# A change to a kernel

A Trainium2 kernel in Tile for eight cores. Each change is traced through the code before it is run; then its result is given, and at the end why.

## The inputs

From the reference program:

~~~python
D_MODEL = 1024
BATCH = 1
SEQ = 256
DEPTH = 2
N_A_LAYERS = DEPTH // 2
N_B_LAYERS = DEPTH - N_A_LAYERS
EPS = 1e-6
GLA_HEADS = 4
GLA_QK_TOT = D_MODEL // 2
GLA_V_TOT = D_MODEL
GLA_DK = GLA_QK_TOT // GLA_HEADS
GLA_DV = GLA_V_TOT // GLA_HEADS
GLA_GATE_RANK = 16
GLA_TAU = 16.0
GLA_CHUNK = 64
GLA_SPLITS = [GLA_QK_TOT, 2 * GLA_QK_TOT, 2 * GLA_QK_TOT + GLA_V_TOT, 2 * GLA_QK_TOT + 2 * GLA_V_TOT]
GLA_IN_TOT = 2 * GLA_QK_TOT + 2 * GLA_V_TOT + GLA_GATE_RANK
FOX_HD = 64
FOX_HEADS = D_MODEL // FOX_HD
FOX_BLOCK = 128
KV_SPLITS = [D_MODEL, 2 * D_MODEL]
KV_TOT = 2 * D_MODEL + FOX_HEADS
PEER_HEADS = 8
PEER_KEYS = 128
PEER_N = PEER_KEYS * PEER_KEYS
PEER_TOPK = 16
PEER_DHALF = 128
PEER_DQ = 2 * PEER_DHALF
PEER_CHUNK = 128
kernel_name = "yoco_gla_fox_peer_hybrid"
_drawn_inputs = setup_float32
def setup_float32(seed: int = 0) -> dict:
    key = jax.random.key(0)
    ks = jax.random.split(key, 20)
    f32 = jnp.float32
    D = D_MODEL
    nrm = lambda k, shp, sc: jax.random.normal(k, shp, f32) * sc
    return {
        'x': nrm(ks[0], (BATCH, SEQ, D), 1.0),
        'norm_mix': 1.0 + nrm(ks[1], (DEPTH, D), 0.02),
        'norm_ffn': 1.0 + nrm(ks[2], (DEPTH, D), 0.02),
        'gla_w_in': nrm(ks[3], (N_A_LAYERS, D, GLA_IN_TOT), D ** -0.5),
        'gla_w_g2': nrm(ks[4], (N_A_LAYERS, GLA_GATE_RANK, GLA_QK_TOT), GLA_GATE_RANK ** -0.5),
        'gla_b_g': nrm(ks[5], (N_A_LAYERS, GLA_QK_TOT), 0.5),
        'gla_norm_o': 1.0 + nrm(ks[6], (N_A_LAYERS, GLA_V_TOT), 0.02),
        'gla_w_o': nrm(ks[7], (N_A_LAYERS, GLA_V_TOT, D), 0.5 * GLA_V_TOT ** -0.5),
        'kv_norm': 1.0 + nrm(ks[8], (D,), 0.02),
        'kv_w': nrm(ks[9], (D, KV_TOT), D ** -0.5),
        'fox_b_f': jax.random.uniform(ks[10], (FOX_HEADS,), f32, 1.0, 4.0),
        'fox_w_q': nrm(ks[11], (N_B_LAYERS, D, D), D ** -0.5),
        'fox_w_o': nrm(ks[12], (N_B_LAYERS, D, D), 0.5 * D ** -0.5),
        'peer_w_q': nrm(ks[13], (DEPTH, D, PEER_HEADS * PEER_DQ), D ** -0.5),
        'peer_sub_keys': nrm(ks[14], (DEPTH, PEER_HEADS, 2, PEER_KEYS, PEER_DHALF), PEER_DHALF ** -0.5),
        'peer_u': nrm(ks[15], (DEPTH, PEER_N, D), D ** -0.5),
        'peer_v': nrm(ks[16], (DEPTH, PEER_N, D), PEER_HEADS ** -0.5),
        'norm_final': 1.0 + nrm(ks[17], (D,), 0.02),
    }
def setup_float32(seed=0):
    import zlib
    import numpy as np
    out = dict(_drawn_inputs(seed))
    spreads = {}
    factors = {'kv_norm': 4.488, 'norm_final': 2.874}
    for name, (base, spread) in spreads.items():
        noise = np.random.default_rng([zlib.crc32(name.encode()), seed]).standard_normal(out[name].shape)
        drawn = base * np.exp(spread * noise) if base else spread * noise
        out[name] = __import__('jax').numpy.asarray(drawn.astype(out[name].dtype))
    for name, factor in factors.items():
        out[name] = (out[name] * factor).astype(out[name].dtype)
    return out
def setup_inputs():
    return {k: jnp.asarray(v).astype(jnp.bfloat16) for k, v in setup_float32(0).items()}
~~~

## The kernel

This version passes the check below. Parts that the changes do not touch are left out, as marked.

~~~python
from contextlib import ExitStack
from concourse import mybir
import concourse.bass as bass
BF = mybir.dt.bfloat16
F32 = mybir.dt.float32
HF = mybir.dt.float16
I32 = mybir.dt.int32
ALU = mybir.AluOpType
AF = mybir.ActivationFunctionType
AX = mybir.AxisListType
GROUP = [list(range(8))]
SP = ("core_a", "core_b", "hbm")
HEAD = ("core_a", "core_b")
EPS = 1e-6
LOGEXP = "natural_log_exp_and_others"
GELU = "gelu_and_others"
DEPTH = 3
def input_shard_spec():
    return {
        "peer_u": (None, SP, None),
        "peer_v": (None, SP, None),
        "peer_w_q": (None, None, SP),
        "peer_sub_keys": (None, SP, None, None, None),
        "gla_w_g2": (None, None, HEAD),
        "gla_b_g": (None, HEAD),
        "gla_norm_o": (None, SP),
        "gla_w_o": (None, None, SP),
        "fox_w_o": (None, None, SP),
        "fox_w_q": (None, None, SP),
        "fox_b_f": (SP,),
    }
SWITCH = 6.0
PE_COL, PE_TICK, PE_BUSY = 0.00052, 3.413, 3060
LOOK = 0.5
class Op:
    def __init__(self, eng, cost, run, reads, writes, seq, table=None):
        self.eng, self.cost, self.run, self.seq, self.table = eng, cost, run, seq, table
        self.reads, self.writes = reads, writes
        self.deps, self.succs, self.gates = set(), set(), []
        self.extra = 0.0
        self.result = None
        self.alts = None
        self.xfer, self.paced = 0.0, False
def region(ap):
    t, dims = ap.tensor, [list(d) for d in ap.ap]
    size = mybir.dt.size(ap.dtype)
    pitch = dims[0][0]
    if pitch <= 0:
        return (t.name, 0, 1 << 30, 0, 128)
    lo = (ap.offset % pitch) * size
    span = sum((n - 1) * st for st, n in dims[1:] if st > 0)
    p0 = ap.offset // pitch
    return (t.name, lo, lo + (span + 1) * size, p0, p0 + dims[0][1])
def overlap(a, b):
    return a[1] < b[2] and b[1] < a[2] and a[3] < b[4] and b[3] < a[4]
class Recorder:
    ENGINES = {"tensor": "PE", "vector": "DVE", "scalar": "ACT", "gpsimd": "Pool", "sync": "SP"}
    LAT = 0.2
    def __init__(self, tc):
        self.tc, self.real, self.ops, self.open = tc, tc.nc, [], None
        self.tiles = {}
        for attr, name in self.ENGINES.items():
            setattr(self, attr, Proxy(self, attr, name))
    def tile(self, t, tag, bufs):
        self.tiles[t.name] = (tag, bufs)
        return t
    def add(self, eng, cost, run, reads, writes, table=None, extra=0.0, gates=()):
        op = Op(eng, cost, run, reads, writes, len(self.ops), table)
        op.extra, op.gates = extra, list(gates)
        if self.open is not None:
            self.open.append(op)
        else:
            self.ops.append(op)
        return op
    def group(self):
        return Group(self)
    def after(self, op, *earlier):
        op.gates += [e for e in earlier if e is not None]
    def either(self, make):
        keep, self.open = self.open, []
        make("DVE")
        make("ACT")
        (a, b), self.open = self.open, keep
        op = self.add("DVE", a.cost, a.run, a.reads, a.writes)
        op.alts = {"DVE": (a.cost, a.run), "ACT": (b.cost, b.run)}
        return op
    def link(self):
        last = {}
# ... lines 89 to 102 left out
    def schedule(self):
# ... lines 104 to 120 left out
        for op in self.ops:
            op.ready = 0.0
            if not waiting[op] and op.eng != "SP":
                for e in op.alts or (op.eng,):
                    avail[e].append(op)
        order, table, spi = [], "E", 0
        columns, flying, wire = {}, [], 0.0
        def start_of(op):
            at = op.ready
            need = {}
            for t in tiles_of[op]:
                if t not in held:
                    need.setdefault(self.tiles[t][0], []).append(t)
            for tag, ts in need.items():
                if len(free[tag]) < len(ts):
                    return None
                at = max(at, sorted(free[tag])[len(ts) - 1])
            return at
        while len(order) < len(self.ops):
            best = None
            for e in engines:
                if e == "SP":
                    cand = [sp[spi]] if spi < len(sp) and not waiting[sp[spi]] else []
                else:
                    cand = avail[e]
# ... lines 146 to 203 left out
            for x in op.succs:
                x.ready = max(x.ready, done + (self.LAT if x.eng != op.eng else 0.07))
                waiting[x] -= 1
                if not waiting[x] and x.eng != "SP":
                    for e in x.alts or (x.eng,):
                        avail[e].append(x)
        order.sort(key=lambda op: (op.start, op.seq))
        return order
    def issue(self):
        E = mybir.EngineType
        order = self.schedule()
        with self.tc.manual_schedule(engines={E.PE, E.Activation, E.DVE, E.Pool, E.SP}):
            for op in order:
                if op.load:
                    self.real.scalar.preload_act_table_set(LOGEXP if op.load == "E" else GELU)
                op.result = op.run()
class Group:
    def __init__(self, rec):
        self.rec = rec
    def __enter__(self):
        self.rec.open = []
        return self
    def __exit__(self, *exc):
        parts, self.rec.open = self.rec.open, None
        reads = sum((p.reads for p in parts), [])
        writes = sum((p.writes for p in parts), [])
        self.op = self.rec.add(parts[0].eng, sum(p.cost for p in parts), lambda: [p.run() for p in parts][-1], reads, writes)
class Proxy:
    def __init__(self, rec, attr, name):
        self.rec, self.attr, self.name = rec, attr, name
    def __getattr__(self, method):
        eng = getattr(self.rec.real, self.attr)
        def call(*args, **kw):
            out = kw["out"] if "out" in kw else args[0]
            outs = [out] + ([kw["accum_out"]] if kw.get("accum_out") is not None else [])
            ins = [a for a in list(args) + list(kw.values()) if isinstance(a, bass.AP) and not any(a is o for o in outs)]
            func = next((a for a in args if isinstance(a, AF)), None)
            table = "E" if func in (AF.Exp, AF.Ln) else "G" if func in (AF.Gelu, AF.Tanh) else None
            return self.rec.add(self.name, cost_of(self.name, method, out, ins), lambda: getattr(eng, method)(*args, **kw), [region(a) for a in ins], [region(o) for o in outs], table)
        return call
def cost_of(eng, method, out, ins):
# ... lines 245 to 255 left out
    if eng == "Pool":
        return 0.5 if n == 1 else 0.08 + 0.0014 * n
    if method in ("tensor_scalar", "tensor_copy") and n > 128 and mybir.dt.size(out.dtype) == 2 and all(mybir.dt.size(a.dtype) == 2 for a in wide):
        return 0.12 + n * 0.00053
    if method == "reciprocal":
        return 0.07 + 0.006 * n
    if method == "tensor_tensor_scan":
        return 0.07 + 0.0021 * n
    return 0.06 + n * (0.00053 if half and n > 128 else 0.00105)
def in_psum(ap):
    return "PS" in str(ap.space)
class Kernel:
    def __init__(self, tc, ins, out, ctx):
        self.tc, self.nc, self.ins, self.out = tc, Recorder(tc), ins, out
        self.cst = ctx.enter_context(tc.sbuf_pool(name="cst", bufs=1))
        self.wts = ctx.enter_context(tc.sbuf_pool(name="wts", bufs=1))
        self.act = ctx.enter_context(tc.sbuf_pool(name="act", bufs=1))
        self.ps = ctx.enter_context(tc.psum_pool(name="ps", bufs=1))
        self.bulk, self.gate, self.paced, self.pe_last, self.block = [], None, False, None, {}
        self.res, self.ht, self.w, self.gr, self.bs, self.rb, self.rc, self.rx, self.og, self.hnp = [{} for _ in range(10)]
    def bank(self, name):
        return self.nc.tile(self.ps.tile([128, 512], F32, name=name, tag="bank", bufs=6), "bank", 6)
    def tbank(self, name, dt=HF):
        return self.nc.tile(self.ps.tile([128, 1024], dt, name=name, tag="tbank", bufs=2), "tbank", 2)
    def sb(self, shape, dt, name, tag=None, bufs=None):
        return self.nc.tile(self.act.tile(shape, dt, name=name, tag=tag or name, bufs=bufs), tag or name, bufs or 1)
    def t5(self, name, shape=None, dt=F32):
        return self.sb(shape or [128, 128], dt, name, tag="t5", bufs=16)
    def copy(self, dst, src, scale=None):
        def make(eng):
            if eng == "ACT":
                self.nc.scalar.activation(dst, src, AF.Copy, **({} if scale is None else {"scale": scale}))
            elif scale is None:
                self.nc.vector.tensor_copy(dst, src)
            else:
                self.nc.vector.tensor_scalar(dst, src, scale, None, ALU.mult)
        return self.nc.either(make)
    def open_block(self, name):
        blk = {"out": {}, "slot": {}}
        for hf in range(2):
            for kind in ("a0", "a1", "a2"):
                blk["out"][kind, hf] = self.sb([128, 8, 128], HF, f"{name}{kind}{hf}", tag="ag", bufs=8)
            blk["out"]["rx", hf] = self.sb([128, 3, 16], HF, f"{name}rx{hf}", tag="rx", bufs=2)
            blk["out"]["gr", hf] = self.sb([128, 8, 16, 16], HF, f"{name}gr{hf}", tag="gr", bufs=2)
            blk["out"]["vr", hf] = self.sb([128, 8, 128], HF, f"{name}vr{hf}", tag="vr", bufs=2)
        outs = [t[:] for t in blk["out"].values()]
        blk["slot"] = {k: i for i, k in enumerate(blk["out"])}
        def run():
            blk["cm"] = self.tc.collective(replica_groups=GROUP, shared_outs=outs, sems=len(outs))
            blk["cc"] = blk["cm"].__enter__()
        blk["open"] = self.nc.add("Pool", 0.3, run, [], [region(o) for o in outs], extra=1.5)
        self.nc.after(blk["open"], *self.block.get("sent", {}).values())
        blk["sent"], blk["left"] = {}, len(outs)
        self.block = blk
    def exchange(self, kind, hf, in_, **kw):
        blk = self.block
        out = blk["out"][kind, hf]
        def run():
            cc = blk["cc"]
            sem = cc.sems[blk["slot"][kind, hf]]
            inc = cc.remote_dma_broadcast_einops(out[:], in_, remote_sem=sem, **kw)
            cc.wait_inc(sem, inc, acquire=[out[:]])
            blk["left"] -= 1
            if not blk["left"]:
                blk["cm"].__exit__(None, None, None)
        src = region(in_)
        op = self.nc.add("Pool", 0.2, run, [src], [region(out[:])], extra=1.2 + 0.75 * (src[2] - src[1]) * (8 if "repeat" in kw else 1) / 2048)
        self.nc.after(op, blk["open"])
        if hf:
            self.nc.after(op, blk["sent"][kind, 0])
        blk["sent"][kind, hf] = op
        return out
    def gather(self, kind, src, hf):
        return self.exchange(kind, hf, src, repeat="R p f -> S p R f")
    def setup(self):
        nc, cst = self.nc, self.cst
        g = nc.gpsimd
        self.ident = cst.tile([128, 128], BF, name="ident")
        g.memset(self.ident[:], 1.0)
        g.affine_select(out=self.ident[:], in_=self.ident[:], pattern=[[-1, 128]], compare_op=ALU.is_equal, fill=0.0, base=0, channel_multiplier=1)
        self.ident16 = cst.tile([128, 128], HF, name="ident16")
        nc.vector.tensor_copy(self.ident16[:], self.ident[:])
        self.identf = cst.tile([128, 128], F32, name="identf")
        nc.vector.tensor_copy(self.identf[:], self.ident[:])
        self.ones16 = cst.tile([128, 128], HF, name="ones16")
        nc.vector.memset(self.ones16[:], 1.0)
        self.onesb = cst.tile([128, 1], BF, name="onesb")
        nc.vector.memset(self.onesb[:], 1.0 / 1024)
        self.onesf = cst.tile([128, 128], F32, name="onesf")
        nc.vector.memset(self.onesf[:], 1.0)
        self.mhalf = cst.tile([128, 1], F32, name="mhalf")
        nc.vector.memset(self.mhalf[:], -0.5)
        self.eps = cst.tile([128, 1], F32, name="eps")
        nc.vector.memset(self.eps[:], EPS)
        self.m01 = cst.tile([128, 128], BF, name="m01")
        g.memset(self.m01[:], 1.0)
        g.affine_select(out=self.m01[:], in_=self.m01[:], pattern=[[1, 128]], compare_op=ALU.is_ge, fill=0.0, base=0, channel_multiplier=-1)
        self.mneg = cst.tile([128, 128], BF, name="mneg")
        g.memset(self.mneg[:], 0.0)
        g.affine_select(out=self.mneg[:], in_=self.mneg[:], pattern=[[-1, 128]], compare_op=ALU.is_ge, fill=-1e30, base=0, channel_multiplier=1)
        self.iota_i = cst.tile([128, 256], I32, name="iota_i")
        g.iota(self.iota_i[:], pattern=[[0, 2], [1, 128]], base=0, channel_multiplier=0)
        self.iota_b = cst.tile([128, 128, 8], HF, name="iota_b")
        g.iota(self.iota_b[:], pattern=[[1, 128], [0, 8]], base=0, channel_multiplier=0, allow_small_or_imprecise_dtypes=True)
        self.sel = cst.tile([2, 2, 128], BF, name="sel")
        g.memset(self.sel[:], 1.0)
        g.affine_select(out=self.sel[:], in_=self.sel[:], pattern=[[-1, 2], [0, 128]], compare_op=ALU.is_equal, fill=0.0, base=0, channel_multiplier=1)
    def load(self, shape, src, name, pool=None, eng=None, tag=None, bufs=None, slow=False):
        pool = pool or self.wts
        t = self.nc.tile(pool.tile(shape, BF, name=name, tag=tag or name, bufs=bufs), tag or name, bufs or 1)
        self.dma(t[:], src, slow)
        return t
    def dma(self, dst, src, slow=False):
        r = region(dst)
        size = (r[2] - r[1]) * (r[4] - r[3])
        gates, self.gate = ([self.gate] if self.gate is not None else []), None
        paced = self.paced
        def run():
            inst = self.nc.real.sync.dma_start(out=dst, in_=src)
            info = mybir.DependencyInfo(mybir.DependencyClass.Sync, mybir.DependencyReason.DATA)
            for g in gates:
                self.tc.add_manual_dep(inst.ins, g.result.ins.name, info, reason="gate")
            if paced and len(self.bulk) >= DEPTH:
                self.tc.add_manual_dep(inst.ins, self.bulk[-DEPTH].ins.name, info, reason="pace")
            self.bulk.append(inst)
            return inst
        op = self.nc.add("SP", 0.37, run, [], [r], extra=2.0, gates=gates)
        op.xfer = size / (180e3 if slow else 330e3)
        op.paced = paced
    def kp(self, ap):
        return ap.rearrange("(k p) e -> p k e", p=128)
    def load_first(self):
        nc, ins = self.nc, self.ins
        xr = ins["x"][0].rearrange("(t p) d -> p t d", p=128)
        self.x = [self.load([128, 1024], xr[:, t, :], f"x{t}", pool=self.act, tag="big2", bufs=6) for t in range(2)]
        self.nr = [self.cst.tile([n, 128], BF, name=f"nrow{i}") for i, n in enumerate((16, 26))]
        self.dma(self.nr[0][:], ins["norm_mix"].rearrange("l (k p) -> (l k) p", p=128))
# ... lines 393 to 396 left out
        self.wl = self.load([128, 8, 16], self.kp(w[:, 3072:3088]), "wl")
        self.wk = self.load([128, 8, 128], self.kp(w[:, bass.ds(hd * 128 + 512, 128)]), "wk", slow=True)
        self.wg2 = self.load([16, 128], ins["gla_w_g2"][0], "wg2")
        self.wq = self.load([128, 8, 128], self.kp(w[:, bass.ds(hd * 128, 128)]), "wq", slow=True)
        self.dma(self.nr[1][24:25, :], ins["gla_b_g"][:, :])
        self.dma(self.nr[1][25:26, :], ins["gla_norm_o"][:, :])
        self.dma(self.nr[1][0:16, :], ins["norm_ffn"].rearrange("l (k p) -> (l k) p", p=128))
        self.dma(self.nr[1][16:24, :], ins["kv_norm"].rearrange("(k p) -> k p", p=128))
        self.wv = self.wts.tile([128, 8, 2, 128], BF, name="wv")
        self.dma(self.wv[:, :, 0, :], self.kp(w[:, bass.ds(pid * 128 + 1024, 128)]))
        self.dma(self.wv[:, :, 1, :], self.kp(w[:, bass.ds(hd * 512 + 1152 - pid * 128, 128)]))
        self.wr = self.load([128, 8, 128], self.kp(w[:, bass.ds(pid * 128 + 2048, 128)]), "wr", slow=True)
        self.u, self.v, self.wpq, self.sk, self.kt, self.wq16 = {}, {}, {}, {}, {}, {}
        self.u[0], self.v[0] = [], []
        self.paced = True
        self.load_u(0, range(4))
        self.xsl = self.load([128, 2, 128], xr[:, :, bass.ds(pid * 128, 128)], "xsl", pool=self.act)
        self.wo = {0: self.load([128, 8, 128], self.kp(ins["gla_w_o"][0]), "wo0", slow=True)}
        self.load_u(0, range(4, 8))
        self.load_route(0)
        self.load_u(0, range(8, 16))
    def load_second(self):
        nc, ins, pid = self.nc, self.ins, self.pid
        kv = ins["kv_w"]
        self.u[1], self.v[1] = [], []
        self.ff = self.load([128, 8, 2], self.kp(kv[:, bass.ds(pid * 2 + 2048, 2)]), "ff")
        self.fk = self.load([128, 8, 128], self.kp(kv[:, bass.ds(pid * 128, 128)]), "fk", slow=True, tag="wk")
        self.fq = self.load([128, 8, 128], self.kp(ins["fox_w_q"][0]), "fq", slow=True, tag="wq")
        self.fv = self.load([128, 8, 128], self.kp(kv[:, bass.ds(pid * 128 + 1024, 128)]), "fv", slow=True, tag="wr")
        bf = self.cst.tile([2, 1], BF, name="bf")
        self.dma(bf[:], ins["fox_b_f"].rearrange("(e o) -> e o", o=1))
        self.bff = self.cst.tile([2, 1], F32, name="bff")
        nc.vector.tensor_copy(self.bff[:], bf[:])
        self.wo[1] = self.load([128, 8, 128], self.kp(ins["fox_w_o"][0]), "wo1", slow=True, tag="wo0")
        self.gfin = self.cst.tile([128, 1024], BF, name="gfin")
        self.dma(self.gfin[:], ins["norm_final"][:].partition_broadcast(128))
        self.load_route(1)
        self.load_u(1, range(16))
    def load_u(self, layer, which):
        u = self.ins["peer_u"][layer].rearrange("(i p) d -> p i d", p=128)
        self.u[layer] += [self.load([128, 1024], u[:, i, :], f"u{layer}_{i}", tag="uv", bufs=22) for i in which]
    def load_v(self, layer):
        v = self.ins["peer_v"][layer].rearrange("(i p) d -> p i d", p=128)
        self.v[layer] = [self.load([128, 1024], v[:, i, :], f"v{layer}_{i}", tag="uv", bufs=22) for i in range(16)]
    def load_route(self, layer):
        self.wpq[layer] = self.load([128, 8, 256], self.kp(self.ins["peer_w_q"][layer]), f"wpq{layer}", tag="wpq", bufs=1)
        self.sk[layer] = self.load([128, 2, 128], self.ins["peer_sub_keys"][layer, 0].rearrange("c n d -> n c d"), f"sk{layer}", tag="sk", bufs=2)
    def prep_norms(self):
        self.nv = self.cst.tile([128, 42], BF, name="nv")
        self.nvf = self.cst.tile([128, 42], F32, name="nvf")
        for i, (lo, n) in enumerate(((0, 16), (16, 26))):
            tb = self.nc.tile(self.ps.tile([128, 1024], BF, name=f"tnv{i}", tag="bank", bufs=6), "bank", 6)
            self.nc.tensor.transpose(tb[:, 0:n], self.nr[i][:], self.ident[0:n, 0:n])
            self.nc.vector.tensor_copy(self.nv[:, lo:lo + n], tb[:, 0:n])
            self.nc.vector.tensor_copy(self.nvf[:, lo:lo + n], tb[:, 0:n])
    def fold(self, w, gi):
        n = w.shape[2]
        out = w[:].bitcast(HF)
        self.nc.gpsimd.tensor_tensor(out, w[:], self.nv[:, gi:gi + 8].unsqueeze(2).to_broadcast([128, 8, n]), ALU.mult)
        return out
    def prep_u(self, layer, gi):
        nc = self.nc
        ut = self.wts.tile([128, 8, 2048], HF, name=f"ut{layer}", tag="ut")
        self.ut = ut
        for q in range(2):
            for k in range(8):
                tb = self.tbank(f"tu{layer}_{q}_{k}", BF)
                with nc.group():
                  for e in range(8):
                    i = 8 * q + e
                    nc.tensor.transpose(tb[:, 128 * e:128 * e + 128], self.u[layer][i][:, 128 * k:128 * k + 128], self.ident[:])
                dst, g = ut[:, k, 1024 * q:1024 * q + 1024], self.nvf[:, gi + k:gi + k + 1]
                self.copy(dst, tb[:], g)
    def fold16(self, w, gi):
        out = w[:].bitcast(HF)
        for k in range(8):
            self.copy(out[:, k, :], w[:, k, :], self.nvf[:, gi + k:gi + k + 1])
        return out
    def prep_keys(self, layer):
        nc = self.nc
        tb = self.tbank(f"tk{layer}", BF)
        for c in range(2):
            nc.tensor.transpose(tb[:, 128 * c:128 * c + 128], self.sk[layer][:, c, :], self.ident[:])
        kt = self.sb([128, 2, 128], BF, f"kt{layer}", tag="kt", bufs=2)
        self.copy(kt[:].rearrange("p c n -> p (c n)"), tb[:, 0:256])
        self.kt[layer] = kt
    def proj(self, ps, w, h):
        with self.nc.group():
            for k in range(8):
                self.nc.tensor.matmul(ps, lhsT=w(k), rhs=h[:, k, :], start=k == 0, stop=k == 7)
    def stats(self, ht, name, key):
        nc = self.nc
        sq = self.sb([128, 8, 128], BF, "sq" + name, tag="big2", bufs=6)
        nc.scalar.activation(sq[:], ht[:], AF.Square)
        pn = self.bank("pn" + name)
        with nc.group():
          for k in range(8):
            nc.tensor.matmul(pn[:, 128:129], lhsT=sq[:, k, :], rhs=self.onesb[:], start=k == 0, stop=k == 7)
        v = self.sb([128, 1], F32, "rv" + name, tag="rv", bufs=2)
        rc = self.sb([128, 1], F32, "rc" + name, tag="rc", bufs=4)
        nc.scalar.activation(v[:], pn[:, 128:129], AF.Identity, bias=self.eps[:])
        nc.gpsimd.tensor_tensor(rc[:], v[:], self.mhalf[:], ALU.pow)
        self.rc[key] = rc
        dg = self.sb([128, 128], HF, "dg" + name, tag="dg", bufs=2)
        nc.vector.tensor_scalar(dg[:], self.ident16[:], rc[:], None, ALU.mult)
        nc.tensor.matmul(pn[:, 0:128], lhsT=self.ones16[:], rhs=dg[:], start=True, stop=True)
        rb = self.sb([128, 128], HF, "rb" + name, tag="rb", bufs=3)
        self.copy(rb[:], pn[:, 0:128])
        self.rb[key] = rb
    def input_norm(self):
        nc = self.nc
        ss = self.sb([128, 2], F32, "ss_x")
        rs = self.sb([128, 2], F32, "rs_x")
        raw, hns = [], []
# ... lines 511 to 516 left out
            hr = self.sb([128, 8, 128], HF, f"hr{t}", tag="big2", bufs=6)
            nc.vector.tensor_tensor(hr[:], tb[:].rearrange("p (k t) -> p k t", k=8), g, ALU.mult)
            raw.append(hr)
            junk = self.sb([128, 1024], BF, f"junk{t}", tag="big2", bufs=6)
# ... lines 521 to 530 left out
            hn = self.sb([128, 8, 128], HF, f"hn0_{t}", tag="big2", bufs=6)
# ... lines 532 to 534 left out
    def input_res(self):
        nc = self.nc
        tb = self.tbank("txs", BF)
        for t in range(2):
            nc.tensor.transpose(tb[:, 128 * t:128 * t + 128], self.xsl[:, t, :], self.ident[:])
            self.res[t] = self.sb([128, 128], F32, f"res0_{t}", tag="res", bufs=4)
            nc.vector.tensor_copy(self.res[t][:], tb[:, 128 * t:128 * t + 128])
    def gla(self, raw, hns):
        nc = self.nc
        V, S, PE = nc.vector, nc.scalar, nc.tensor
# ... lines 545 to 601 left out
        po = [self.bank(f"po{h}") for h in R2]
# ... lines 603 to 622 left out
            ob = self.sb([128, 128], HF, f"ob{h}", tag="ob", bufs=4)
            V.tensor_tensor(ob[:], sr[h][:], ro[h][:], ALU.mult)
            self.og[h] = self.gather("a0", ob[:], h)
    def out_proj(self, og, layer, hf):
        pw = self.bank(f"pw{layer}{hf}")
        self.proj(pw[:, 0:128], lambda k: self.wo[layer][:, k, :], og)
        self.ht[hf] = self.add_residual(pw[:, 0:128], f"m{layer}{hf}", hf)
    def add_residual(self, ps, name, hf, gather=True):
        nc = self.nc
        res = self.sb([128, 128], F32, "res" + name, tag="res", bufs=4)
        hb = self.sb([128, 128], HF, "hb" + name, tag="hb", bufs=3)
        self.last_hb = nc.vector.tensor_tensor(hb[:], ps, self.res[hf][:], ALU.add)
        nc.vector.tensor_tensor(res[:], ps, self.res[hf][:], ALU.add)
        self.res[hf] = res
        if not gather:
            return hb
        return self.gather("a1" if name[0] == "m" else "a2", hb[:], hf)
    def route(self, layer, hf, ht):
        nc = self.nc
        V, S = nc.vector, nc.scalar
        n = f"{layer}{hf}"
        T = lambda shape, dt, name: self.sb(shape, dt, name + n, tag="r" + name, bufs=2)
# ... lines 645 to 673 left out
        def pairs(o, a, b):
            yield o[:, 0:16], a[:, 0:1].to_broadcast([128, 16]), b
            yield o[:, 16:31], a[:, 1:16], b[:, 0:1].to_broadcast([128, 15])
            for lo, na, nb, at in ((1, 3, 7, 31), (4, 4, 2, 52)):
                yield o[:, at:at + na * nb].rearrange("p (a b) -> p a b", a=na), a[:, lo:lo + na].unsqueeze(2).to_broadcast([128, na, nb]), b[:, 1:1 + nb].unsqueeze(1).to_broadcast([128, na, nb])
# ... lines 679 to 692 left out
    def gates(self, layer, hf):
        nc = self.nc
        V, S = nc.vector, nc.scalar
        n = f"{layer}{hf}"
        T = lambda shape, dt, name: self.sb(shape, dt, name + n, tag="r" + name, bufs=2)
# ... lines 698 to 709 left out
        z = T([128, 1], F32, "z")
        V.tensor_scalar(dd[:], th[:], -1.0, 1.0, ALU.mult, ALU.add)
        V.reciprocal(dd[:], dd[:])
        V.scalar_tensor_tensor(ge[:], th[:], 1.0, dd[:], ALU.add, ALU.mult, accum_out=z[:])
        V.reciprocal(z[:], z[:])
        V.tensor_scalar(rt[:, 2, :], ge[:], z[:], None, ALU.mult)
        tr = self.tbank("trt" + n)
        nc.tensor.transpose(tr[0:48, 0:128], rt[:].rearrange("p q k -> p (q k)"), self.ident16[:])
        rs = T([48, 128], HF, "rs")
        self.copy(rs[:], tr[0:48, 0:128])
        self.rx[hf] = self.exchange("rx", hf, rs[:], rearrange="R (q k) (S t) -> S (R k) q t", sizes={"q": 3, "k": 16, "S": 8, "R": 8})
    def gate_matrix(self, layer, hf):
        nc = self.nc
        V, S = nc.vector, nc.scalar
# ... lines 724 to 726 left out
        for q in range(2):
            sl = slice(8 * q, 8 * q + 8)
            bc = lambda r: rx[:, r, sl].unsqueeze(1).to_broadcast([128, 128, 8])
            jo = self.sb([128, 128, 8], HF, f"jo{n}{q}", tag="jo", bufs=3)
            io = self.sb([128, 128, 8], HF, f"io{n}{q}", tag="io", bufs=3)
            V.tensor_tensor(io[:], self.iota_b[:], bc(0), ALU.is_equal)
            V.tensor_tensor(jo[:], self.iota_b[:], bc(1), ALU.is_equal)
            V.tensor_tensor(io[:], io[:], bc(2), ALU.mult)
            for b in range(2):
                pg = self.bank(f"pg{n}_{q}{b}")
                with nc.group():
                  for tt in range(4):
                    t = 4 * b + tt
                    nc.tensor.matmul(pg[:, 128 * tt:128 * tt + 128], lhsT=jo[:, :, t], rhs=io[:, :, t], start=True, stop=True)
                t0 = 8 * q + 4 * b
                self.copy(gs[:, :, :, t0:t0 + 4].rearrange("p s i t -> p t s i"), pg[:].rearrange("p (t s i) -> p t s i", t=4, s=8))
        self.gr[hf] = self.exchange("gr", hf, gs[:], rearrange="R p S i t -> S p R i t")
    def normed(self, layer, hf):
        self.hnp[hf] = self.sb([128, 8, 128], HF, f"hnp{layer}{hf}", tag="hnp", bufs=2)
        self.nc.vector.tensor_tensor(self.hnp[hf][:], self.ht[hf][:], self.rb[hf][:].unsqueeze(1).to_broadcast([128, 8, 128]), ALU.mult)
    def hidden(self, layer, hf):
        w = self.sb([128, 16, 128], HF, f"w{layer}{hf}", tag="w", bufs=2)
        self.w[hf] = w
        nc = self.nc
        for b in range(4):
            ph = self.bank(f"ph{layer}{hf}_{b}")
            for e in range(4):
                i = 4 * b + e
                self.proj(ph[:, 128 * e:128 * e + 128], lambda k: self.ut[:, k, 128 * i:128 * i + 128], self.hnp[hf])
                nc.after(nc.ops[-1], self.pe_last)
                self.pe_last = nc.ops[-1]
            self.nc.scalar.activation(w[:, 4 * b:4 * b + 4, :].rearrange("p a b -> p (a b)"), ph[:], AF.Gelu)
    def experts_out(self, layer, hf):
        nc = self.nc
        gr = self.gr[hf]
        w = self.w[hf]
        for q in range(4):
            wv = w[:, 4 * q:4 * q + 4, :].rearrange("p i (r t) -> p r i t", r=8)
            nc.vector.tensor_tensor(wv, wv, gr[:, :, 4 * q:4 * q + 4, :], ALU.mult)
        po = [self.bank(f"pvo{layer}{hf}_{b}") for b in range(2)]
        for i in range(16):
            with nc.group() as grp:
              for b in range(2):
                nc.tensor.matmul(po[b][:], lhsT=w[:, i, :], rhs=self.v[layer][i][:, 512 * b:512 * b + 512], start=i == 0, stop=i == 15)
            nc.after(grp.op, self.pe_last)
            self.pe_last = grp.op
        vo = self.sb([128, 8, 128], HF, f"vo{layer}{hf}", tag="big2", bufs=6)
        for b in range(2):
            self.copy(vo[:, 4 * b:4 * b + 4, :].rearrange("p a b -> p (a b)"), po[b][:])
        vr = self.exchange("vr", hf, vo[:], rearrange="R p S f -> S p R f")
        pr = self.bank(f"prs{layer}{hf}")
        with nc.group():
            for r in range(8):
                if layer == 0:
                    nc.tensor.matmul(pr[:, 0:128], lhsT=vr[:, r, :], rhs=self.ident16[:], start=r == 0, stop=r == 7)
                else:
                    nc.tensor.matmul(pr[:, 0:128], lhsT=self.ident16[:], rhs=vr[:, r, :], start=r == 0, stop=False)
            if layer:
                nc.tensor.matmul(pr[:, 0:128], lhsT=self.res[hf][:], rhs=self.identf[:], start=False, stop=True)
        if layer == 0:
            self.ht[hf] = self.add_residual(pr[:, 0:128], f"p{layer}{hf}", hf)
        else:
            ft = self.sb([128, 128], HF, f"ft{hf}", tag="ob", bufs=4)
            nc.vector.tensor_copy(ft[:], pr[:, 0:128])
            self.ht[hf] = self.gather("a2", ft[:], hf)
    def fox(self, hf, ht):
        nc = self.nc
        V, S = nc.vector, nc.scalar
        n = str(hf)
        self.stats(ht, "f" + n, hf)
        pf = self.bank("pf" + n)
        self.proj(pf[0:2, 384:512], lambda k: self.ff[:, k, :], ht)
        self.proj(pf[:, 0:128], lambda k: self.fk[:, k, :], ht)
        self.proj(pf[:, 128:256], lambda k: self.fq[:, k, :], ht)
        rb, rc = self.rb[hf], self.rc[hf]
        with nc.group():
          for k in range(8):
            nc.tensor.matmul(pf[:, 256:384], lhsT=ht[:, k, :], rhs=self.fv[:, k, :], start=k == 0, stop=k == 7)
        z, az, mz, c = [self.t5(x + n, [2, 128]) for x in ("fz", "faz", "fmz", "fc")]
        V.tensor_tensor(z[:], pf[0:2, 384:512], rb[0:2, :], ALU.mult)
        S.activation(az[:], z[:], AF.Abs, bias=self.bff[:])
        V.tensor_scalar(mz[:], z[:], self.bff[:], 0.0, ALU.add, ALU.min)
        S.activation(az[:], az[:], AF.Exp, scale=-1.0)
        S.activation(az[:], az[:], AF.Ln, bias=1.0)
        if hf == 0:
            self.fch = self.sb([2, 256], BF, "fch")
            self.fcl = self.sb([2, 256], BF, "fcl")
            self.fkb = self.sb([128, 256], HF, "fkb")
            self.fvb = self.sb([128, 2, 128], HF, "fvb")
            self.fcl_last = self.sb([2, 1], F32, "fclast")
        kb, vb, ch, cl = self.fkb, self.fvb, self.fch, self.fcl
        sl = slice(128 * hf, 128 * hf + 128)
        V.tensor_tensor_scan(c[:], mz[:], az[:], self.fcl_last[:] if hf else 0.0, ALU.add, ALU.subtract)
        if hf == 0:
            V.tensor_copy(self.fcl_last[:], c[:, 127:128])
        V.tensor_scalar(ch[:, sl], c[:], -1.0, None, ALU.mult)
        V.scalar_tensor_tensor(cl[:, sl], c[:], -1.0, ch[:, sl], ALU.mult, ALU.subtract)
        qb = self.sb([128, 128], HF, "fqb" + n, tag="fqb", bufs=2)
        V.tensor_tensor(kb[:, sl], pf[:, 0:128], rb[:], ALU.mult)
        V.scalar_tensor_tensor(qb[:], pf[:, 128:256], 0.125, rb[:], ALU.mult, ALU.mult)
        S.activation(vb[:, hf, :], pf[:, 256:384], AF.Copy, scale=rc[:])
        nk = 128 * (hf + 1)
        mx = self.sb([128, 2], F32, "fmx" + n, tag="fmx", bufs=2)
        s = [self.bank(f"fs{n}{h}")[:, 0:nk] for h in range(2)]
        for h in range(2):
            d = s[h]
            r = slice(64 * h, 64 * h + 64)
            with nc.group():
                nc.tensor.matmul(d, lhsT=qb[r, :], rhs=kb[r, 0:nk], start=True, stop=False)
                nc.tensor.matmul(d, lhsT=self.sel[:, h, :], rhs=ch[:, 0:nk], start=False, stop=False)
                nc.tensor.matmul(d, lhsT=self.sel[:, h, :], rhs=cl[:, 0:nk], start=False, stop=False)
                nc.tensor.matmul(d[:, nk - 128:nk], lhsT=self.ident[:], rhs=self.mneg[:], start=False, stop=True)
        for h in range(2):
            V.tensor_reduce(mx[:, h:h + 1], s[h], axis=AX.X, op=ALU.max)
        V.tensor_scalar(mx[:], mx[:], -1.0, None, ALU.mult)
        p = self.sb([128, 2, nk], HF, "fp" + n)
        sm = self.sb([128, 2], F32, "fsm" + n, tag="fsm", bufs=2)
        for h in range(2):
            S.activation(p[:, h, :], s[h], AF.Exp, bias=mx[:, h:h + 1], accum_out=sm[:, h:h + 1])
        V.reciprocal(sm[:], sm[:])
        tb = self.tbank("ftb" + n)
        pT = self.sb([128, 2, nk], HF, "fpT" + n)
        for h in range(2):
            V.tensor_scalar(p[:, h, :], p[:, h, :], sm[:, h:h + 1], None, ALU.mult)
            for b in range(hf + 1):
                nc.tensor.transpose(tb[:, nk * h + 128 * b:nk * h + 128 * b + 128], p[:, h, 128 * b:128 * b + 128], self.ident16[:])
        V.tensor_copy(pT[:].rearrange("p a b -> p (a b)"), tb[:, 0:2 * nk])
        po = self.bank("fpo" + n)
        for h in range(2):
            with nc.group():
              for b in range(hf + 1):
                nc.tensor.matmul(po[64 * h:64 * h + 64, 0:128], lhsT=vb[:, b, 64 * h:64 * h + 64], rhs=pT[:, h, 128 * b:128 * b + 128], start=b == 0, stop=b == hf)
        ob = self.sb([128, 128], HF, "fob" + n, tag="ob", bufs=4)
        V.tensor_copy(ob[:], po[:, 0:128])
        self.og[hf] = self.gather("a0", ob[:], hf)
    def store(self, dst, src):
        self.nc.add("SP", 0.4, lambda: self.nc.real.sync.dma_start(out=dst, in_=src), [region(src)], [], extra=2.0)
    def final(self, hf):
        nc = self.nc
        n = str(hf)
        fa = self.ht[hf]
        ss = self.sb([128, 2], F32, "ss_f" + n)
        junk = self.sb([128, 8, 128], BF, "junkf" + n, tag="big2", bufs=6)
        nc.scalar.activation(junk[:], fa[:], AF.Square, scale=1.0 / 32, accum_out=ss[:, 0:1])
        nc.vector.tensor_scalar(ss[:, 0:1], ss[:, 0:1], EPS, None, ALU.add)
        nc.gpsimd.tensor_tensor(ss[:, 1:2], ss[:, 0:1], self.mhalf[:], ALU.pow)
        o = self.sb([128, 1024], BF, "ofin" + n, tag="big2", bufs=6)
        for h in range(2):
            sl = slice(512 * h, 512 * h + 512)
            nc.vector.scalar_tensor_tensor(o[:, sl], fa[:].rearrange("p r d -> p (r d)")[:, sl], ss[:, 1:2], self.gfin[:, sl], ALU.mult, ALU.mult)
            self.store(self.out[0, 128 * hf:128 * hf + 128, sl], o[:, sl])
    def peer(self, layer):
        for hf in range(2):
            self.stats(self.ht[hf], f"p{layer}{hf}", hf)
            self.route(layer, hf, self.ht[hf])
            self.normed(layer, hf)
            self.gates(layer, hf)
        self.pe_last = None
        for hf in range(2):
            self.gate_matrix(layer, hf)
        for hf in range(2):
            self.hidden(layer, hf)
        for hf in range(2):
            self.experts_out(layer, hf)
    def run(self):
        nc = self.nc
        nc.real.scalar.preload_act_table_set(LOGEXP)
        self.load_first()
        self.setup()
        self.open_block("l0")
        self.prep_norms()
        self.gla(*self.input_norm())
        self.input_res()
        self.wq16[0] = self.fold16(self.wpq[0], 16)
        self.prep_keys(0)
        self.prep_u(0, 16)
        for hf in range(2):
            self.out_proj(self.og[hf], 0, hf)
        self.gate = self.last_hb
        self.load_v(0)
        self.load_second()
        self.peer(0)
        self.ff = self.fold(self.ff, 32)
        self.fk = self.fold16(self.fk, 32)
        self.fq = self.fold16(self.fq, 8)
        self.fv = self.fold16(self.fv, 32)
        self.wq16[1] = self.fold16(self.wpq[1], 24)
        self.prep_keys(1)
        self.prep_u(1, 24)
        self.open_block("l1")
        for hf in range(2):
            self.fox(hf, self.ht[hf])
        for hf in range(2):
            self.out_proj(self.og[hf], 1, hf)
        self.gate = self.last_hb
        self.load_v(1)
        self.peer(1)
        for hf in range(2):
            self.final(hf)
        nc.issue()
def kernel(tc, ins, outs):
    with ExitStack() as ctx:
        Kernel(tc, ins, outs[0], ctx).run()
~~~

## The check

Each version is built for the chip and then run in the instruction-level simulator with its race detector on. The run must end, and the outputs must be finite and agree with the reference within bounds. A version can fail by a data race, a semaphore race, a deadlock, NaN or inf, wrong values, a read of memory that it has not written, or a refusal by the build. The simulator fills memory that was never written with NaN and refuses most reads of bytes that still belong to an earlier tile. Tile gives a tile its slot at its first write; tiles of one tag take their slots in the order in which the code first writes them, while other ready work may be reordered; a deadlock over slots is found when the kernel is built.

## Change 1, to the kernel above

~~~diff
--- before.py
+++ after.py
@@ -28,6 +28,7 @@
         "fox_w_o": (None, None, SP),
         "fox_w_q": (None, None, SP),
         "fox_b_f": (SP,),
+        "norm_final": (SP,),
     }
 SWITCH = 6.0
 PE_COL, PE_TICK, PE_BUSY = 0.00052, 3.413, 3060
@@ -294,10 +295,15 @@
         blk = {"out": {}, "slot": {}}
         for hf in range(2):
             for kind in ("a0", "a1", "a2"):
-                blk["out"][kind, hf] = self.sb([128, 8, 128], HF, f"{name}{kind}{hf}", tag="ag", bufs=8)
+                if (name, kind) == ("l1", "a2"):
+                    blk["out"][kind, hf] = self.sb([128, 8, 65], F32, f"{name}{kind}{hf}", tag="fa", bufs=2)
+                else:
+                    blk["out"][kind, hf] = self.sb([128, 8, 128], HF, f"{name}{kind}{hf}", tag="ag", bufs=6)
             blk["out"]["rx", hf] = self.sb([128, 3, 16], HF, f"{name}rx{hf}", tag="rx", bufs=2)
             blk["out"]["gr", hf] = self.sb([128, 8, 16, 16], HF, f"{name}gr{hf}", tag="gr", bufs=2)
-            blk["out"]["vr", hf] = self.sb([128, 8, 128], HF, f"{name}vr{hf}", tag="vr", bufs=2)
+        blk["out"]["vr", 0] = self.sb([128, 8, 128], HF, f"{name}vr0", tag="vr0")
+        blk["out"]["vr", 1] = self.sb([128, 8, 64], HF, f"{name}vr1", tag="vr1")
+        blk["out"]["vs", 1] = self.sb([128, 8, 64], HF, f"{name}vs1", tag="vs1")
         outs = [t[:] for t in blk["out"].values()]
         blk["slot"] = {k: i for i, k in enumerate(blk["out"])}
         def run():
@@ -322,7 +328,7 @@
         op = self.nc.add("Pool", 0.2, run, [src], [region(out[:])], extra=1.2 + 0.75 * (src[2] - src[1]) * (8 if "repeat" in kw else 1) / 2048)
         self.nc.after(op, blk["open"])
         if hf:
-            self.nc.after(op, blk["sent"][kind, 0])
+            self.nc.after(op, blk["sent"].get((kind, 0)))
         blk["sent"][kind, hf] = op
         return out
     def gather(self, kind, src, hf):
@@ -428,7 +434,7 @@
         self.bff = self.cst.tile([2, 1], F32, name="bff")
         nc.vector.tensor_copy(self.bff[:], bf[:])
         self.wo[1] = self.load([128, 8, 128], self.kp(ins["fox_w_o"][0]), "wo1", slow=True, tag="wo0")
-        self.gfin = self.cst.tile([128, 1024], BF, name="gfin")
+        self.gfin = self.cst.tile([128, 128], BF, name="gfin")
         self.dma(self.gfin[:], ins["norm_final"][:].partition_broadcast(128))
         self.load_route(1)
         self.load_u(1, range(16))
@@ -454,19 +460,19 @@
         out = w[:].bitcast(HF)
         self.nc.gpsimd.tensor_tensor(out, w[:], self.nv[:, gi:gi + 8].unsqueeze(2).to_broadcast([128, 8, n]), ALU.mult)
         return out
-    def prep_u(self, layer, gi):
-        nc = self.nc
-        ut = self.wts.tile([128, 8, 2048], HF, name=f"ut{layer}", tag="ut")
+    def prep_u(self, layer):
+        nc = self.nc
+        ut = self.wts.tile([128, 8, 2048], BF, name=f"ut{layer}", tag="ut")
         self.ut = ut
-        for q in range(2):
-            for k in range(8):
+        for q in range(4):
+            for k in range(0, 8, 2):
                 tb = self.tbank(f"tu{layer}_{q}_{k}", BF)
                 with nc.group():
-                  for e in range(8):
-                    i = 8 * q + e
-                    nc.tensor.transpose(tb[:, 128 * e:128 * e + 128], self.u[layer][i][:, 128 * k:128 * k + 128], self.ident[:])
-                dst, g = ut[:, k, 1024 * q:1024 * q + 1024], self.nvf[:, gi + k:gi + k + 1]
-                self.copy(dst, tb[:], g)
+                  for kk in range(2):
+                    for e in range(4):
+                      o = 512 * kk + 128 * e
+                      nc.tensor.transpose(tb[:, o:o + 128], self.u[layer][4 * q + e][:, 128 * (k + kk):128 * (k + kk) + 128], self.ident[:])
+                self.copy(ut[:, k:k + 2, 512 * q:512 * q + 512], tb[:].rearrange("p (k e) -> p k e", k=2))
     def fold16(self, w, gi):
         out = w[:].bitcast(HF)
         for k in range(8):
@@ -743,7 +749,10 @@
         self.gr[hf] = self.exchange("gr", hf, gs[:], rearrange="R p S i t -> S p R i t")
     def normed(self, layer, hf):
         self.hnp[hf] = self.sb([128, 8, 128], HF, f"hnp{layer}{hf}", tag="hnp", bufs=2)
-        self.nc.vector.tensor_tensor(self.hnp[hf][:], self.ht[hf][:], self.rb[hf][:].unsqueeze(1).to_broadcast([128, 8, 128]), ALU.mult)
+        hg = self.sb([128, 8, 128], HF, f"hg{layer}{hf}", tag="big2", bufs=6)
+        g = self.nv[:, 16 + 8 * layer:24 + 8 * layer]
+        self.nc.vector.tensor_tensor(hg[:], self.ht[hf][:], g.unsqueeze(2).to_broadcast([128, 8, 128]), ALU.mult)
+        self.nc.vector.tensor_tensor(self.hnp[hf][:], hg[:], self.rb[hf][:].unsqueeze(1).to_broadcast([128, 8, 128]), ALU.mult)
     def hidden(self, layer, hf):
         w = self.sb([128, 16, 128], HF, f"w{layer}{hf}", tag="w", bufs=2)
         self.w[hf] = w
@@ -764,30 +773,50 @@
             wv = w[:, 4 * q:4 * q + 4, :].rearrange("p i (r t) -> p r i t", r=8)
             nc.vector.tensor_tensor(wv, wv, gr[:, :, 4 * q:4 * q + 4, :], ALU.mult)
         po = [self.bank(f"pvo{layer}{hf}_{b}") for b in range(2)]
-        for i in range(16):
-            with nc.group() as grp:
-              for b in range(2):
-                nc.tensor.matmul(po[b][:], lhsT=w[:, i, :], rhs=self.v[layer][i][:, 512 * b:512 * b + 512], start=i == 0, stop=i == 15)
-            nc.after(grp.op, self.pe_last)
-            self.pe_last = grp.op
-        vo = self.sb([128, 8, 128], HF, f"vo{layer}{hf}", tag="big2", bufs=6)
-        for b in range(2):
-            self.copy(vo[:, 4 * b:4 * b + 4, :].rearrange("p a b -> p (a b)"), po[b][:])
-        vr = self.exchange("vr", hf, vo[:], rearrange="R p S f -> S p R f")
+        vo = self.sb([128, 2, 512], HF, f"vo{layer}{hf}", tag="big2", bufs=6)
         pr = self.bank(f"prs{layer}{hf}")
-        with nc.group():
-            for r in range(8):
-                if layer == 0:
-                    nc.tensor.matmul(pr[:, 0:128], lhsT=vr[:, r, :], rhs=self.ident16[:], start=r == 0, stop=r == 7)
-                else:
-                    nc.tensor.matmul(pr[:, 0:128], lhsT=self.ident16[:], rhs=vr[:, r, :], start=r == 0, stop=False)
-            if layer:
-                nc.tensor.matmul(pr[:, 0:128], lhsT=self.res[hf][:], rhs=self.identf[:], start=False, stop=True)
+        def expert(i, b, cols):
+            nc.tensor.matmul(po[b][:], lhsT=w[:, i, :], rhs=cols(self.v[layer][i]), start=i == 0, stop=i == 15)
+        def chain(op):
+            nc.after(op, self.pe_last)
+            self.pe_last = op
+        def total(vr, o, last):
+            with nc.group():
+                for r in range(8):
+                    if layer == 0:
+                        nc.tensor.matmul(o, lhsT=vr[:, r, :], rhs=self.ident16[:], start=r == 0, stop=r == 7)
+                    else:
+                        nc.tensor.matmul(o, lhsT=self.ident16[:], rhs=vr[:, r, :], start=r == 0, stop=False)
+                if layer:
+                    nc.tensor.matmul(o, lhsT=self.res[hf][:], rhs=self.identf[:, last], start=False, stop=True)
+        if hf == 0:
+            for i in range(16):
+                with nc.group() as grp:
+                    for b in range(2):
+                        expert(i, b, lambda v: v[:, 512 * b:512 * b + 512])
+                chain(grp.op)
+            for b in range(2):
+                self.copy(vo[:, b, :], po[b][:])
+            vr = self.exchange("vr", hf, vo[:].rearrange("p b (s f) -> p (b s) f", f=128), rearrange="R p S f -> S p R f")
+            total(vr, pr[:, 0:128], slice(0, 128))
+        else:
+            for b in range(2):
+                for i in range(0, 16, 2):
+                    with nc.group() as grp:
+                        for e in range(2):
+                            expert(i + e, b, lambda v: v[:].rearrange("p (s b f) -> p b s f", b=2, f=64)[:, b])
+                    chain(grp.op)
+                self.copy(vo[:, b, :], po[b][:])
+                vr = self.exchange(("vr", "vs")[b], hf, vo[:, b, :].rearrange("p (s f) -> p s f", f=64), rearrange="R p S f -> S p R f")
+                sl = slice(64 * b, 64 * b + 64)
+                total(vr, pr[sl, 0:128] if layer == 0 else pr[:, sl], sl)
         if layer == 0:
             self.ht[hf] = self.add_residual(pr[:, 0:128], f"p{layer}{hf}", hf)
         else:
-            ft = self.sb([128, 128], HF, f"ft{hf}", tag="ob", bufs=4)
-            nc.vector.tensor_copy(ft[:], pr[:, 0:128])
+            ft = self.sb([128, 65], F32, f"ft{hf}", tag="ft", bufs=2)
+            nc.vector.tensor_tensor(ft[:, 0:64].bitcast(HF), pr[:, 0:128], self.gfin[:], ALU.mult)
+            junk = self.sb([128, 128], BF, f"jf{hf}", tag="jf", bufs=2)
+            nc.scalar.activation(junk[:], pr[:, 0:128], AF.Square, scale=1.0 / 32, accum_out=ft[:, 64:65])
             self.ht[hf] = self.gather("a2", ft[:], hf)
     def fox(self, hf, ht):
         nc = self.nc
@@ -866,15 +895,14 @@
         n = str(hf)
         fa = self.ht[hf]
         ss = self.sb([128, 2], F32, "ss_f" + n)
-        junk = self.sb([128, 8, 128], BF, "junkf" + n, tag="big2", bufs=6)
-        nc.scalar.activation(junk[:], fa[:], AF.Square, scale=1.0 / 32, accum_out=ss[:, 0:1])
+        nc.vector.tensor_reduce(ss[:, 0:1], fa[:, :, 64:65].rearrange("p r o -> p (r o)"), axis=AX.X, op=ALU.add)
         nc.vector.tensor_scalar(ss[:, 0:1], ss[:, 0:1], EPS, None, ALU.add)
         nc.gpsimd.tensor_tensor(ss[:, 1:2], ss[:, 0:1], self.mhalf[:], ALU.pow)
-        o = self.sb([128, 1024], BF, "ofin" + n, tag="big2", bufs=6)
+        o = self.sb([128, 8, 128], BF, "ofin" + n, tag="big2", bufs=6)
         for h in range(2):
-            sl = slice(512 * h, 512 * h + 512)
-            nc.vector.scalar_tensor_tensor(o[:, sl], fa[:].rearrange("p r d -> p (r d)")[:, sl], ss[:, 1:2], self.gfin[:, sl], ALU.mult, ALU.mult)
-            self.store(self.out[0, 128 * hf:128 * hf + 128, sl], o[:, sl])
+            r = slice(4 * h, 4 * h + 4)
+            self.copy(o[:, r, :], fa[:, r, 0:64].bitcast(HF), ss[:, 1:2])
+            self.store(self.out[0, 128 * hf:128 * hf + 128, 512 * h:512 * h + 512], o[:, r, :].rearrange("p r d -> p (r d)"))
     def peer(self, layer):
         for hf in range(2):
             self.stats(self.ht[hf], f"p{layer}{hf}", hf)
@@ -899,7 +927,7 @@
         self.input_res()
         self.wq16[0] = self.fold16(self.wpq[0], 16)
         self.prep_keys(0)
-        self.prep_u(0, 16)
+        self.prep_u(0)
         for hf in range(2):
             self.out_proj(self.og[hf], 0, hf)
         self.gate = self.last_hb
@@ -912,7 +940,7 @@
         self.fv = self.fold16(self.fv, 32)
         self.wq16[1] = self.fold16(self.wpq[1], 24)
         self.prep_keys(1)
-        self.prep_u(1, 24)
+        self.prep_u(1)
         self.open_block("l1")
         for hf in range(2):
             self.fox(hf, self.ht[hf])
~~~

### Trace

1. The hunks in order:
   - The shard spec gains `norm_final`, 128 values per core.
   - `open_block`: tag `ag` goes from 8 to 6 bufs; l1 `a2` becomes F32 [128,8,65] under tag `fa`; `vr` becomes tags `vr0`, `vr1` and `vs1`.
   - `exchange`: the gate lookup uses `.get`.
   - `gfin` shrinks to [128,128].
   - `prep_u`: loses the gain, stores BF, and uses a new loop order over `tbank`.
   - `normed`: new `hg` in `big2`, read with `nv`.
   - `experts_out`: hf 1 is split into column halves, with new `total`, `ft` and `jf`.
   - `final`: reads sums from column 64 and scales packed halves.
   - Two `prep_u` calls lose an argument.

2. Block slots and counts. Keys are hf 0: a0, a1, a2, rx, gr (0 to 4); hf 1: the same (5 to 9); then ("vr",0)=10, ("vr",1)=11, ("vs",1)=12. `outs` comes from the same dictionary, so index 12 is the `vs1` tile. `left` starts at 13. Exchanges per block are ten of the first five kinds, one vr for hf 0, and vr and vs for hf 1, which makes 13. `__exit__` therefore runs exactly at the last one. Within a block each exchange has its own semaphore, so no wait can be met by the increment of another exchange of that block. For ("vs",1), `blk["sent"].get(("vs", 0))` gives None, and `after` filters None.

3. Can `ag` with 6 bufs deadlock? l0 takes all 6. l1 needs 4 at once (a0 and a1 for two halves). At that open, l0's a0 pair was last read by `out_proj(…, 0, hf)`, and its a1 pair by `stats`, `route` and `normed` of `peer(0)`. The l0 a2 pair is still held as fox's `ht`. 6 − 2 = 4, exactly enough. The open does not need the a2 slots freed, and fox's reads of a2 do not need the open. `fa` has 2 slots for 2 tiles. `vr0`, `vr1` and `vs1` have one each; l0's tiles are freed by `total` before anything that depends on l1. No cycle.

4. Space. `ag`+`fa` is 6·2048 + 2·2080 = 16448 against 16384. The vr tags total 4096, as before. `gfin` drops by 1792. `ft` and `jf` add 576 and 512. The net falls.

5. `prep_u`. For q=0, k=0, columns `512*kk+128*e` hold u[e] columns 128·kk. The copy sends them to `ut[:, 0:2, 0:512]`. At q=3, k=6, e=3, kk=1, u[15] columns 896..1023 land at tb 896 and go to ut[:,7,1920:2048]. `hidden` reads 128·i with i=15, which is 1920: it matches. The tb is 1024 BF, which is 2048 B, one bank. `proj` now multiplies BF `ut` with HF `hnp`; `out_proj` already pairs BF `wo` with HF `og`. The gain moves to `normed`.

6. `normed`. `nv[:, 16+8*layer:24+8*layer]` is 16:24 or 24:32. `prep_norms` puts `nr[1]` rows 0..15 (norm_ffn) at 16..31, so these are the right rows, and partition p, column k matches ht [p,k,t]. `hg` is written and then read on VectorE under Tile's dependencies. In `big2` the first writes run sq, hg, sq, hg, vo. Each is short-lived and none waits on a later one, so six slots suffice.

7. hf 1 experts. The view "p (s b f) -> p b s f" at b gives columns 128s+64b+f, so po[b] column 64s+f. Exchange piece S=s is 64 wide, matching out [128,8,64]. Slice b of core s's 128 columns is `sl`. The moving operand is [128,8,64] against an output of [128,512]: 512 elements each and 2 KiB, one bank. Would a shape check object? The element counts agree; the printed lines show no such check, and this remains a small doubt. start falls at i=0 and stop at i=15, with one bank per b.

8. `total`, layer 0. For hf 1, `pr[0:64, 0:128]` and then `pr[64:128, 0:128]`, with out [64,128] from lhsT [128,64]. The Trainium skill's PSUM page has `first_mm` clear bits only in the written quadrants: 0–1, then 2–3. Row f+64b is the right d. Layer 1 writes `pr[:, 0:64]` and then `pr[:, 64:128]` in the same quadrants. Does the second start destroy the first half? Only bits are cleared, not data, and the first group has already ended: groups are single scheduled ops, so they do not interleave. `identf[:, last]` with lhsT `res` gives res rows `sl` transposed, [128,64].

9. Slot order for banks in hf 1: as recorded, before `schedule` orders the ops, the first writes are po[0], pr, po[1]. If po[1] must follow pr, it waits for the vr exchange, which needs only po[0]. No cycle; six bufs cover the two po banks and pr. For `uv`, v0 stays held until the b=1 trips. The u1 loads on SP wait for that, and nothing that the l0 experts need stands behind them on SP, because v0 is loaded first.

10. `vo` halves. The vr exchange reads `vo[:,0,:]` while the copy of b=1 writes `vo[:,1,:]`: bytes 0..1023 against 1024..2047, disjoint. For hf 0, "p b (s f) -> p (b s) f" merges contiguous dims into [128,8,128].

11. `ft`. VectorE writes 64 F32 words viewed as 128 HF (bytes 0..255); ScalarE's `accum_out` writes bytes 256..259. All 260 are written before the gather reads them. `region` on the bitcast gives pitch 130·2 and the same bytes. VectorE has one PSUM input (`pr`) and one SBUF input (`gfin`). Two engines read one bank, which Tile serializes. Can packed halves look like NaN as F32? An all-ones F32 exponent needs the upper half's fp16 exponent to be 31, so only a non-finite half could do it.

12. `gfin` holds this core's 128 gains, broadcast over tokens; layer 1's `pr` is [token, own column], so the multiply is right. Squares scaled by 1/32 sum over 128 columns; `final` adds eight cores' sums, then EPS and pow −0.5. That is the mean over 1024.

13. `final`. `fa[:, :, 64:65]` with a size-1 last dim merges to step 65, count 8, for the reduce; whether the merge accepts a unit dim cannot be read here, though it names a valid pattern. `fa[:, r, 0:64].bitcast(HF)` is [128,4,128] with step 130, matching `o[:, r, :]`. Scale `ss[:, 1:2]` is a [P,1] operand, as `rc` is in fox. Stores of 512 columns are rank-ordered, so d = 128r+f.

14. Weighing. Counts, slots, halves and gains all close. Partly unseen are `schedule`, `link` and `cost_of`. The riskiest new access is the second start in layer 1's shared `pr` bank, closed by group-at-a-time issue and by bits-only clearing. What residue there is lies in builder checks on the 3-D moving operand and the unit-dim merge. The forecast is a pass.

Verdict before the run: it passes the check (chance of passing: 80 in 100).

### Result

The version passed the check.

## Why change 1 passed

A near version produced NaN or inf:

~~~text
concourse.bass_interp.WorkerFailure: Worker process crashed during simulation: 2 (exit code 1), 3 (exit code 1), 4 (exit code 1)
Worker 2 raised bass_rust.NonfiniteError: ft0_588 has 7 nan elements, 0.042067307692307696%
(The other workers' errors are in this exception's `raised`, and on stderr.)
~~~

From that version to this one:

~~~diff
--- before.py
+++ after.py
@@ -297,5 +297,5 @@
             for kind in ("a0", "a1", "a2"):
                 if (name, kind) == ("l1", "a2"):
-                    blk["out"][kind, hf] = self.sb([128, 8, 130], HF, f"{name}{kind}{hf}", tag="fa", bufs=2)
+                    blk["out"][kind, hf] = self.sb([128, 8, 65], F32, f"{name}{kind}{hf}", tag="fa", bufs=2)
                 else:
                     blk["out"][kind, hf] = self.sb([128, 8, 128], HF, f"{name}{kind}{hf}", tag="ag", bufs=6)
@@ -814,8 +814,8 @@
             self.ht[hf] = self.add_residual(pr[:, 0:128], f"p{layer}{hf}", hf)
         else:
-            ft = self.sb([128, 130], HF, f"ft{hf}", tag="ft", bufs=2)
-            nc.vector.tensor_tensor(ft[:, 0:128], pr[:, 0:128], self.gfin[:], ALU.mult)
+            ft = self.sb([128, 65], F32, f"ft{hf}", tag="ft", bufs=2)
+            nc.vector.tensor_tensor(ft[:, 0:64].bitcast(HF), pr[:, 0:128], self.gfin[:], ALU.mult)
             junk = self.sb([128, 128], BF, f"jf{hf}", tag="jf", bufs=2)
-            nc.scalar.activation(junk[:], pr[:, 0:128], AF.Square, scale=1.0 / 32, accum_out=ft[:, 128:130].bitcast(F32))
+            nc.scalar.activation(junk[:], pr[:, 0:128], AF.Square, scale=1.0 / 32, accum_out=ft[:, 64:65])
             self.ht[hf] = self.gather("a2", ft[:], hf)
     def fox(self, hf, ht):
@@ -896,5 +896,5 @@
         fa = self.ht[hf]
         ss = self.sb([128, 2], F32, "ss_f" + n)
-        nc.vector.tensor_reduce(ss[:, 0:1], fa[:, :, 128:130].bitcast(F32).rearrange("p r o -> p (r o)"), axis=AX.X, op=ALU.add)
+        nc.vector.tensor_reduce(ss[:, 0:1], fa[:, :, 64:65].rearrange("p r o -> p (r o)"), axis=AX.X, op=ALU.add)
         nc.vector.tensor_scalar(ss[:, 0:1], ss[:, 0:1], EPS, None, ALU.add)
         nc.gpsimd.tensor_tensor(ss[:, 1:2], ss[:, 0:1], self.mhalf[:], ALU.pow)
@@ -902,5 +902,5 @@
         for h in range(2):
             r = slice(4 * h, 4 * h + 4)
-            self.copy(o[:, r, :], fa[:, r, 0:128], ss[:, 1:2])
+            self.copy(o[:, r, :], fa[:, r, 0:64].bitcast(HF), ss[:, 1:2])
             self.store(self.out[0, 128 * hf:128 * hf + 128, 512 * h:512 * h + 512], o[:, r, :].rearrange("p r d -> p (r d)"))
     def peer(self, layer):
~~~

The place that could most easily have broken is the packed tile `ft`, which carries fp16 data and an fp32 sum of squares in one gathered buffer. The near version made it `[128, 130], HF` and wrote the sum through `accum_out=ft[:, 128:130].bitcast(F32)`. Each row then holds two HF elements that are really the two halves of an fp32 number. The low half is arbitrary mantissa bits; where its five fp16 exponent bits are all ones it reads as NaN or inf.

The message fits: `ft0_588 has 7 nan elements, 0.042067307692307696%`. 128·130 is 16640, and 7/16640 is that percentage, so the tile was judged as HF. About one low half in 32 would be hit by chance, or 4 of 128; 7 is of that order. Which instruction tripped the check is not named; likely it was the gather's read of `ft[:]`, which takes no bitcast and so is judged as HF.

This version declares `ft = self.sb([128, 65], F32, ...)`, and the a2 destination F32 too. The sum is then a true fp32 element. The 64 words holding HF pairs read as NaN or inf only if an upper half has fp16 exponent 31, since the fp32 exponent's eight bits contain those five. Finite products never have that. The rule comes from the message and the number formats, not a skill page.

On a chip. No chip run of this version is shown, and a pass in the simulator leaves that open.

The trace in hindsight. The forecast was right. Step 11 decided it: it asked whether packed halves can look like NaN as F32 and closed it correctly, since a finite upper half cannot fill the F32 exponent. It did not ask the reverse, an fp32 sum seen as HF, which is what the near version hit.

Step 6 is false in "In `big2` the first writes run sq, hg, sq, hg, vo": each `experts_out` call writes its own `vo`, so the printed lines of one `peer` call give sq, hg, sq, hg, vo, vo; six slots still suffice. Step 9 is too broad in "The u1 loads on SP wait for that": with 22 `uv` slots the first six u1 tiles can take slots that u0 has left, so only the last ten need slots of v0; its conclusion stands.

The pass settles the open doubts of steps 7 and 13, the 3-D moving operand and the unit-dim merge. Step 14 ranked the shared `pr` bank as riskiest instead of the packed tile. `schedule`, `link` and `cost_of` stayed partly unseen.

To carry over. When a change packs fp16 data and an fp32 value into one tile, check what bit patterns each part shows under the dtype of every view through which it is read, which is the tile's declared dtype where the read takes no bitcast: finite fp16 pairs are finite as fp32, but the low half of an fp32 can be NaN as fp16.
